# A change to a kernel

A Trainium2 kernel in raw Bass. Each change is traced through the code before it is run; then its result is given, and at the end why.

## The inputs

From the reference program:

~~~python
D_MODEL = 1024
BATCH = 1
SEQ = 512
DEPTH = 1
N_MIXERS = 2
N_ATTN_LAYERS = (DEPTH + N_MIXERS - 1) // N_MIXERS
N_FOURIER_LAYERS = DEPTH // N_MIXERS
N_DIFF_HEADS = 8
DIFF_HEAD_DIM = D_MODEL // N_DIFF_HEADS // 2
DIFF_V_DIM = 2 * DIFF_HEAD_DIM
Q_BLOCK = 128
N_FOURIER_GROUPS = 4
FOURIER_GROUP_DIM = D_MODEL // N_FOURIER_GROUPS
N_EXPERT_GROUPS = 4
EXPERTS_PER_GROUP = 4
N_EXPERTS = N_EXPERT_GROUPS * EXPERTS_PER_GROUP
EXPERT_TOP_K = 2
D_EXPERT = D_MODEL // 2
N_ADA = 6
ADA_INIT_SCALE = 0.5
EPS = 1e-6
DEPTH_2 = 2
N_ATTN_HEADS = 8
HEAD_DIM = D_MODEL // 16
ATTN_DIM = N_ATTN_HEADS * HEAD_DIM
FORGET_BIAS_MEAN = 3.0
POOL_WINDOWS = (2, 4, 8, 16)
N_POOL_GROUPS = len(POOL_WINDOWS)
POOL_GROUP_DIM = D_MODEL // 8
POOL_DIM = N_POOL_GROUPS * POOL_GROUP_DIM
EVEN_IN_DIM = 3 * ATTN_DIM + N_ATTN_HEADS + POOL_DIM
EVEN_MIX_DIM = ATTN_DIM + POOL_DIM
CONV_DIM = D_MODEL
CONV_WIDTH = 31
D_FF = 2816
FFN_CONV_WIDTH = 3
N_EVEN = (DEPTH_2 + 1) // 2
def setup_inputs(seed=0):
    out = dict(first_inputs(seed))
    for name, value in second_inputs(seed + 1).items():
        if name != "x":
            out[name + "_2"] = value
    return out
def setup_inputs(seed=0):
    import zlib
    import numpy as np
    out = dict(_drawn_inputs(seed))
    spreads = {}
    factors = {'norm_mix': 5.969,
     'norm_ffn': 4.306,
     'attn_lam_q1': 200.0,
     'attn_lam_k1': 53.16,
     'attn_lam_q2': 8.0,
     'attn_lam_k2': 8.0,
     'attn_subln': 6.316,
     'router_group_b': 8.0,
     'router_expert_b': 8.0,
     'even_q_norm_g_2': 6.118,
     'even_k_norm_g_2': 4.964,
     'odd_dw_b_2': 3.254,
     'odd_ln_b_2': 6.627,
     'ffn_conv_b_2': 3.172}
    for name, (base, spread) in spreads.items():
        noise = np.random.default_rng([zlib.crc32(name.encode()), seed]).standard_normal(out[name].shape)
        drawn = base * np.exp(spread * noise) if base else spread * noise
        out[name] = __import__('jax').numpy.asarray(drawn.astype(out[name].dtype))
    for name, factor in factors.items():
        out[name] = (out[name] * factor).astype(out[name].dtype)
    return out
~~~

## The kernel

This version passes the check below. Parts that the changes do not touch are left out, as marked.

~~~python
from contextlib import ExitStack
import concourse.bass as bass
from concourse import mybir
F32 = mybir.dt.float32
F32R = mybir.dt.float32r
I32 = mybir.dt.int32
U32 = mybir.dt.uint32
ALU = mybir.AluOpType
ACT = mybir.ActivationFunctionType
AX = mybir.AxisListType
P = 128
T = 512
NT = T // P
D = 1024
KC = D // P
H = 8
# ... lines 17 to 22 left out
FC = FF // P
WIN = (2, 4, 8, 16)
TAPS = 31
SLOTS = 4
AHEAD = 2
RING = 12
# ... lines 29 to 31 left out
PHASE = 56
MEAN = 6
EPS = 1e-6
BIG = 1e30
LAST_FIRST = [KC - 1, KC - 2] + list(range(KC - 2))
# ... lines 37 to 45 stand in the diff
SPREAD_AFTER = {15: 4, 16: 5, 18: 6, 19: 7}
OUT_BANKS = (3, 5, 1, 7, 3, 5, 1, 7)
OUT_EARLY = {22: ((0, 4), (1, 4)), 23: ((0, 5), (1, 5)), 24: ((0, 0), (1, 0), (2, 4)), 25: ((0, 1), (1, 1), (2, 5)),
             26: ((2, 0), (2, 1), (0, 6), (1, 6)), 27: ((2, 6), (0, 2), (1, 2), (2, 2)),
             28: ((3, 4), (3, 5), (3, 0), (3, 1)), 29: ((0, 7), (1, 7), (2, 7), (3, 6)), 30: ((3, 2), (3, 7))}
class Cols:
    def __init__(self, widths):
        self.at, self.n = {}, 0
        for name, w in widths:
            self.at[name] = (self.n, w)
            self.n += w
    def __getitem__(self, name):
        a, w = self.at[name]
# ... lines 59 to 67 left out
class Stream:
    def __init__(self, sem, name, src, raw, hi, lo, loaded=None, before=0):
        self.src, self.raw, self.hi, self.lo = src, raw, hi, lo
        self.loaded = [sem(f"{name}_loaded{s}") for s in range(SLOTS)] if loaded is None else loaded
        self.before = before
        self.hi_done = sem(f"{name}_hi_done")
        self.lo_done = sem(f"{name}_lo_done")
        self.used = sem(f"{name}_used")
    def load(self, sp, i, c, src_i=None):
        s = c % SLOTS
        j = i if src_i is None else src_i
        src = self.src[j:j + 1, s] if isinstance(j, int) else self.src[bass.ds(j, 1), s]
        sp.wait_ge(self.lo_done, i * SLOTS + (c + 1))
        sp.dma_start(self.raw[:, s, :], src).then_inc(self.loaded[s], 16)
    def split_hi(self, act, i, c):
        s = c % SLOTS
        act.wait_ge(self.loaded[s], i * 16 + (self.before + 16 * (c // SLOTS + 1)))
        act.wait_ge(self.used, i * SLOTS + (c + 1))
        act.activation(self.hi[:, s, :], self.raw[:, s, :], ACT.Copy).then_inc(self.hi_done, 1)
    def split_lo(self, dve, i, c):
        s = c % SLOTS
        dve.wait_ge(self.hi_done, i * SLOTS + (c + 1))
        dve.tensor_tensor(self.lo[:, s, :], self.raw[:, s, :], self.hi[:, s, :].bitcast(F32),
                          ALU.subtract).then_inc(self.lo_done, 1)
# ... lines 92 to 98 left out
class ExpertStream:
    def __init__(self, sem, src, ring, hi, lo, loaded):
        self.src, self.ring, self.hi, self.lo = src, ring, hi, lo
        self.loaded = loaded
        self.hi_done = sem("m_hi_done")
        self.lo_done = sem("m_lo_done")
        self.used = sem("m_used")
    def load(self, sp, base, i, c):
        sp.wait_ge(self.lo_done, base + (c + 1))
        src = self.src[i:i + 1, c] if isinstance(i, int) else self.src[bass.ds(i, 1), c]
        sp.dma_start(self.ring[:, c], src).then_inc(self.loaded[c][0], 16)
    def split_hi(self, act, base, lap, c):
        loaded, before = self.loaded[c % RING]
        act.wait_ge(loaded, lap * 16 + (before + 16 * (c // RING + 1)))
        act.wait_ge(self.used, base + (c + 1))
        act.activation(self.hi[c % PARTS_M], self.ring[:, c % RING], ACT.Copy).then_inc(self.hi_done, 1)
    def split_lo(self, dve, base, c):
        dve.wait_ge(self.hi_done, base + (c + 1))
        dve.tensor_tensor(self.lo[c % PARTS_M], self.ring[:, c % RING], self.hi[c % PARTS_M].bitcast(F32),
                          ALU.subtract).then_inc(self.lo_done, 1)
# ... lines 119 to 124 left out
def build(nc, a, out):
    ctx = ExitStack()
    with ctx:
        def sb(name, shape, dt=F32, stack=ctx):
            return stack.enter_context(nc.sbuf_tensor(name, shape, dt))
        def sem(name):
            return ctx.enter_context(nc.semaphore(name))
# ... lines 132 to 183 left out
        with ExitStack() as st:
# ... lines 185 to 198 left out
            r_kept = const[:, CONST["before"].start:CONST["before"].start + T]
            sel = const[:, CONST["before"].start:CONST["dist"].stop].rearrange("p (h c) -> p h c", h=H)
            pt2 = sb("pt2", [P, 2, NT, P], stack=st)
            fl = sb("fl", [P, 5, NT * H], stack=st)
            cq, fix16 = o_std, o_r.rearrange("p t h -> p (t h)").rearrange("p (n c) -> p n c", n=2)
            gain_q = o_ssq[:, 0, 0:1]
        with ExitStack() as st:
            gv_hi = sb("gv_hi", [P, FC, T], F32R, stack=st)
            gv_lo = sb("gv_lo", [P, FC, T], F32R, stack=st)
# ... lines 208 to 222 stand in the diff
                pos_of = sb("pos_of", [P, 2, NT, NE], stack=st2)
                first_of = sb("first_of", [P, NT, P], F32R, stack=st2)
                pos_first = sb("pos_first", [P, P], stack=st2)[:, 0:NT]
                sb("h_tok_at", [P, KC * T - 2 * NT * NE * (FIELDS + 1) - T - P], stack=st2)
                h_tok = sb("h_tok", [P, NT, D], stack=st2)
            y_tok = sb("y_tok", [P, 2, NT, D], stack=st)
            e_x0 = sb("e_x0", [P, D], stack=st)
# ... lines 230 to 266 left out
        ps = ctx.enter_context(nc.psum_tensor("ps", [P, 8, T], F32))
        SSQ, RB = 7, 6
# ... lines 269 to 287 left out
        def C(name, i=0, w=None):
            s = CONST[name]
            return const[:, s] if w is None else const[:, s.start + i:s.start + i + w]
        def PR(name, i=0, w=None):
            s = PARAM[name]
            return param[:, s] if w is None else param[:, s.start + i:s.start + i + w]
        def PR_at(name, i, per=1, off=0):
            s = PARAM[name]
            at = i * per + (s.start + off)
            return param[:, at:at + 1] if isinstance(i, int) else param[:, bass.ds(at, 1)]
        sa = Stream(sem, "a", a["w_a"], raw, w_hi, w_lo)
        def sems(names):
            return [sem(n) for n in names.split()]
        in_const, in_x, in_x1, in_param, in_c = sems("in_const in_x in_x1 in_param in_c")
        in_ada = [sem(f"in_ada{f}") for f in range(KC)]
        in_late = [sem(f"in_late{s}") for s in range(SLOTS)]
        sb_ = Stream(sem, "b", a["w_b"], raw, w_hi, w_lo, in_late, 16 * KC)
        fetched = [sem(f"fetched{s}") for s in range(2)]
        sm = ExpertStream(sem, a["w_m"], ring, [w_hi[:, s] for s in range(SLOTS)] + [m_hi[:, s] for s in range(PARTS_M - SLOTS)],
# ... lines 307 to 309 left out
        ones_done, cond_done = sems("ones_done cond_done")
        ada_step, mod_done, rb_copied = sems("ada_step mod_done rb_copied")
        late_done = sem("late_done")
        x_new, sq_done, sq_free = sems("x_new sq_done sq_free")
        std_done, rstd_done, rms_step, rb_done = sems("std_done rstd_done rms_step rb_done")
        t_done, hhi_done, hlo_done = sems("t_done hhi_done hlo_done")
        acc_free, v_mm, v_out = sems("acc_free v_mm v_out")
        lam_step, lam_mm, lam_e = sems("lam_step lam_mm lam_e")
        hd_ready, s_ready, s_free, nm_ready, exp_ready = sems("hd_ready s_ready s_free nm_ready exp_ready")
        r_ready, c_ready, a_ready = sems("r_ready c_ready a_ready")
        tr_ready, pt_ready, o_ready, o_copied, o_squared = sems("tr_ready pt_ready o_ready o_copied o_squared")
        o_std_done, o_r_done, o_scaled, o_tr = sems("o_std_done o_r_done o_scaled o_tr")
        h_turned, h_tok_done, shift_done, h_stored, router_mm = sems("h_turned h_tok_done shift_done h_stored router_mm")
        wr_step, bias_mm, gain_diag_done, shift_in, std_split = sems("wr_step bias_mm gain_diag_done shift_in std_split")
        route, route_sel, route_exp, rounds_done = sems("route route_sel route_exp rounds_done")
        onehot_done, slots_done, slot_idx, iota_done, idx_ready = sems("onehot_done slots_done slot_idx iota_done idx_ready")
        first_turned, first_hi, first_lo = lam_mm, bias_mm, wr_step
        e_turned, e_hi_done, e_lo_done = sems("e_turned e_hi_done e_lo_done")
        silu_done, hid_done, hid_turned, hid_hi_done, hid_lo_done = sems(
            "silu_done hid_done hid_turned hid_hi_done hid_lo_done")
        y_evicted, scattered, y_free, y_added, y_turned = sems("y_evicted scattered y_free y_added y_turned")
        y_loaded = in_ada
        out_sem = sem("out_sem")
        w2_in, b_sq, b_ms, b_ln, b_rt, qk_new = sems("w2_in b_sq b_ms b_ln b_rt qk_new")
        v2_done, zeroed, u2_done = sems("v2_done zeroed u2_done")
        wf_hi_done, f_mm, f_copied = lam_e, v_mm, cond_done
        wf_done = sem("wf_done")
        f_step, f_exp = sems("f_step f_exp")
        negc_done, glu_zero = ones_done, rb_copied
        sel_done = sem("sel_done")
        c_stored, c_spread = in_c, y_loaded
        win_step, mix_step, mixed_done, pool_mm = sems("win_step mix_step mixed_done pool_mm")
        g_ck, g_nck, g_s, g_free, g_nm, g_exp, g_r, g_p = sems(
            "g_ck g_nck g_s g_free g_nm g_exp g_r g_p")
        g_tr, g_pt, g_o, g_hi, g_lo = sems("g_tr g_pt g_o g_hi g_lo")
# ... lines 345 to 351 stand in the diff
        @block.sync
        def _(sp):
            sp.dma_start(cond[:], a["c"]).then_inc(in_c, 16)
            sp.dma_start(x[:, 0:KC // 2], a["x"][0]).then_inc(in_x, 16)
# ... lines 356 to 358 left out
            for f in range(KC):
                sp.dma_start(ada[:, f], a["ada_a"][f]).then_inc(in_ada[f], 16)
                if f < SLOTS:
                    sa.load(sp, 0, f)
# ... lines 363 to 383 left out
            sp.dma_start(shift_read[:], s_dram.broadcast_to([P, D])).then_inc(shift_in, 16)
# ... lines 385 to 415 left out
            sp.dma_start(w_pool[:], a["w_pool"]).then_inc(w2_in, 16)
            sp.dma_start(w_f[:], a["w_f"]).then_inc(w2_in, 16)
            def spread_neg_c(h):
                if h >= 4:
                    sp.wait_ge(g_free, 2 * NT * (h // 2 - 1))
                sp.dma_start(nck[:, h % 4], c_dram[h:h + 1].broadcast_to([P, T])).then_inc(c_spread[h % 4], 16)
            for c in range(SLOTS, 5 * SLOTS):
                sb_.load(sp, c // SLOTS, c % SLOTS)
                if c == Q2 + 4 + SLOTS:
                    sp.wait_ge(negc_done, 1 + 1)
                    sp.dma_start(c_dram, negc[0:H]).then_inc(c_stored, 16)
                    sp.wait_ge(c_stored, 16 + 16)
                    for h in range(1, 4):
# ... lines 429 to 435 stand in the diff
                sp.wait_ge(x_new, 6 * KC + n + 1)
                sp.dma_start(out[:, m], x[:, m]).then_inc(out_sem, 16)
            sp.wait_ge(out_sem, 16 * KC)
        @block.scalar
        def _(act):
            norm = [0]
            def rms_square(n, j, k, ready=None, src=x, sem=x_new):
                if j == 0:
                    sqrt_table()
                if ready is not None:
                    act.wait_ge(sem, ready + j + 1)
                act.wait_ge(sq_free, KC * n + j + 1)
                act.activation(tmp[:, j % 4], src[:, k], ACT.Square).then_inc(sq_done, 1)
            def squares_of_both(ready):
                for j, k in enumerate(LAST_FIRST):
                    act.wait_ge(x_new, ready + j + 1)
                    act.wait_ge(sq_free, KC * 2 + max(4, 2 * j - 2))
                    act.activation(tmp[:, j % 4], x[:, k], ACT.Square).then_inc(sq_done, 1)
            def sqrt_table():
                act.activation(scrap[:, 0:1], ones[:, 0:1], ACT.Sqrt)
            def rms_squares(n, ready=None, src=x, order=range(KC), sem=x_new):
                for j, k in enumerate(order):
                    rms_square(n, j, k, ready, src, sem)
            def gained_hi(k, f, ready):
                act.wait_ge(x_new, ready + k + 1)
                act.activation(h_hi[:, k], x[:, k], ACT.Copy, scale=PR("ffn_norm", f * KC + k, 1)).then_inc(hhi_done, 1)
# ... lines 462 to 471 left out
            def rms_std(n):
                act.wait_ge(sq_free, 4 + KC * (n + 1))
                act.activation(std, ps[:, sum_bank(n), 0:P], ACT.Sqrt, bias=C("eps"), scale=1.0 / D).then_inc(std_done, 1)
            def hi_parts(at, bias=None, after={}):
                for k in range(KC):
                    act.wait_ge(t_done, at + k + 1)
                    if bias is None:
                        ins = act.activation(h_hi[:, k], tmp[:, k % 4], ACT.Copy)
                    else:
                        ins = act.activation(h_hi[:, k], tmp[:, k % 4], ACT.Identity, bias=bias(k))
                    ins.then_inc(hhi_done, 1)
# ... lines 483 to 490 left out
            for k in range(KC):
# ... lines 492 to 494 left out
                act.activation(tmp[:, k % 4], x[:, k], ACT.Square).then_inc(sq_done, 1)
# ... lines 496 to 498 left out
            for k in range(KC):
                act.wait_ge(t_done, k + 1)
                act.activation(h_hi[:, k], tmp[:, k % 4], ACT.Identity, bias=mod[:, k:k + 1]).then_inc(hhi_done, 1)
                sa.split_hi(act, 0, k + 1)
            def stage_bias(h):
                if h >= 2:
                    act.wait_ge(s_free, NT * (h - 1))
                act.activation(hd_bias[:, h % 2], C("dist"), ACT.Copy, scale=C("slope", h, 1)).then_inc(hd_ready, 1)
# ... lines 507 to 512 left out
            for b in range(2 * NT):
# ... lines 514 to 518 left out
                act.activation(v[:, t, n * T:(n + 1) * T], ps[:, b], ACT.Copy).then_inc(v_out, 1)
# ... lines 520 to 525 left out
            def exps(g, half):
                act.wait_ge(nm_ready, g + 1)
                act.activation(at_p[:, g % 2 * 2 + half], at_p[:, g % 2 * 2 + half], ACT.Exp,
                               bias=at_nm[:, g % 2, half:half + 1],
# ... lines 530 to 547 left out
            def o_hi(h):
                act.wait_ge(o_tr, h + 1)
                act.activation(h_hi[:, h], ps[:, o_bank(h)], ACT.Copy, scale=subln[:, 0:1]).then_inc(hhi_done, 1)
# ... lines 551 to 599 left out
            for t in range(NT):
                act.wait_ge(h_turned, t + 1)
                act.activation(h_tok[:, t].rearrange("p (b c) -> p b c", b=2), ps[:, turned_at(t):turned_at(t) + 2], ACT.Copy,
                               scale=r_tok[:, t:t + 1]).then_inc(h_tok_done, 1)
# ... lines 604 to 683 left out
            def ln_qk(i, key):
                act.wait_ge(b_ms, 2 * i + key + 1)
                bank = SSQ if i else 2 + key
                act.activation(sq2[:, key], ps[:, bank], ACT.Ln, bias=C("eps")).then_inc(b_ln, 1)
            def exp_qk(i, key):
                act.wait_ge(b_ln, 2 * i + key + 1)
                act.activation(sq2[:, key], sq2[:, key], ACT.Exp, scale=-0.5).then_inc(b_rt, 1)
            def evict_u(i):
                sb_.multiplied(act, 0, U2 + 3 * i)
                act.activation(u2[:, i, 16:], ps[:, 1], ACT.Copy).then_inc(u2_done, 1)
            def pooled_hi(g):
                act.wait_ge(pool_mm, g + 1)
                act.activation(a_hi[:, NG + g], ps[:, SSQ], ACT.Copy, scale=PR("pool_scale", g, 1)).then_inc(hhi_done, 1)
            def first_neg_c():
                act.wait_ge(g_ck, 1)
                act.activation(nck[:, 0], ps[:, 0], ACT.Copy).then_inc(g_nck, 1)
# ... lines 700 to 711 left out
            def g_out_hi(both):
                i, q = both // NT, both % NT
                act.wait_ge(g_o, both + 1)
                act.activation(a_hi[:, i, q * P:(q + 1) * P], ps[:, RB, 0:P], ACT.Copy).then_inc(g_hi, 1)
            act.wait_ge(f_step, 2)
            act.activation(fl[:, 2], fl[:, 1], ACT.Exp, scale=-1.0).then_inc(f_exp, 1)
# ... lines 718 to 732 left out
            for g in range(GSTEPS):
                i, t = g // 8, g % 8
                more = i + 1 < H // 2
# ... lines 736 to 767 left out
            def ffn_act(f, n, t_at, i0, c0):
                rms_std(n)
                sb_.split_hi(act, i0, c0 + AHEAD)
                def up(it, first):
                    for c in range(SLOTS):
# ... lines 773 to 777 left out
                        act.activation(tmp[:, c], ps[:, c], ACT.Identity,
                                       scale=PR_at("ffn_w", it, 6, 3 * p + (f * 2 + val) * 3 * FC + 2),
                                       bias=PR_at("ffn_b", it, 2, p + (f * 2 + val) * FC)).then_inc(tap0, 1)
                        if val:
# ... lines 782 to 784 left out
                            at = slice(p, p + 1) if first else bass.ds(it * 2 + p, 1)
                            act.activation(gv_hi[:, at], tmp[:, c:c + 1], ACT.Copy).then_inc(ghi_done, 1)
                up(0, True)
                with act.Fori(1, 2 * FC // SLOTS) as it:
                    up(it, False)
                last = FC if f == 0 else FC - AHEAD
                i1, c1 = i0 + 2 * FC // SLOTS, c0
                with act.Fori(0, FC // SLOTS) as it:
                    for c in range(SLOTS):
                        sb_.split_hi(act, it + i1, c1 + c + AHEAD)
                for c in range(FC // SLOTS * SLOTS, last):
                    sb_.split_hi(act, i1, c1 + c + AHEAD)
            ffn_act(0, 4, 3 * KC, 6, 0)
            rms_squares(5, ready=4 * KC, order=LAST_FIRST)
# ... lines 799 to 832 stand in the diff
            for k in range(KC):
                act.wait_ge(t_done, 5 * KC + k + 1)
                act.activation(act_out[:, k], tmp[:, k % 4], ACT.Silu, bias=PR("ln_b", k, 1)).then_inc(ln_silu, 1)
                act.wait_ge(ln_silu, k + 1)
                act.activation(c_hi[:, k], act_out[:, k], ACT.Copy).then_inc(hhi_done, 1)
# ... lines 838 to 840 left out
        def _(pe):
            def rms_sum(n, k, src=None):
                pe.wait_ge(sq_done, KC * n + k + 1)
                sum_of(tmp[:, k % 4] if src is None else src[:, k], 0, k == 0, k == KC - 1, bank=sum_bank(n))
            def sum_of(sq, at, first, end, by=None, bank=SSQ):
# ... lines 846 to 849 left out
            def spread(rows, bank):
                for t in range(NT):
                    last = pe.matmul(ps[:, bank, t * P:(t + 1) * P], C("pick", t * P, P), rows, start=True, stop=True,
                                     skip_group_check=True)
# ... lines 854 to 867 left out
            def parts_made(k, at):
                pe.wait_ge(hlo_done, at + k + 1)
# ... lines 870 to 983 left out
            pe.matmul(ps[:, RB, LAM_AT:LAM_AT + 2], ones[0:DH, :], lam_prod[0:DH, :], start=True, stop=True,
                      skip_group_check=True).then_inc(lam_mm, 1)
# ... lines 986 to 1075 left out
            def slots_of(made):
                pe.wait_ge(onehot_done, made)
                for b in range(2 * NT):
                    last = pe.matmul(ps[:, SSQ, 0:NE * FIELDS], onehot[:, b // NT, b % NT],
                                     tok_table[:, b].rearrange("p e f -> p (e f)"), start=(b == 0), stop=(b == 2 * NT - 1),
                                     skip_group_check=True)
# ... lines 1082 to 1119 left out
            def expert_down(base, c0, n):
                pe.wait_ge(hid_lo_done, n + 2)
                pe.wait_ge(y_evicted, n + 1)
                for f in range(FEC):
                    sm.ready(pe, base, c0 + f)
                    for half in range(2):
                        hi, lo = sm.parts(c0 + f, half, T)
                        dst = ps[:, 5 + half]
# ... lines 1128 to 1169 left out
            for t in range(NT):
                pe.wait_ge(y_added, t + 1)
                for k in LAST_FIRST:
                    ins = pe.transpose(ps[:, k, t * P:(t + 1) * P], y_tok[:, 0, t, k * P:(k + 1) * P], C("ident"))
# ... lines 1174 to 1242 left out
            def running_sum():
                pe.wait_ge(f_step, 4)
                first = True
                for t in range(NT):
                    for j in range(t + 1):
                        last = pe.matmul(ps[:, RB, (NT + t) * H:(NT + t + 1) * H], C("upto") if j == t else ones[:],
                                         fl[:, 4, j * H:(j + 1) * H], start=first, stop=(j == t), skip_group_check=True)
                        first = False
# ... lines 1251 to 1268 left out
            def g_scores(both):
# ... lines 1270 to 1280 left out
                for j in range(2):
                    pe.matmul(ps[:, 2 * j, q * P:(q + 1) * P], C("ident"), C("causal"), start=False, stop=True,
                              skip_group_check=True).then_inc(g_s, 1)
# ... lines 1284 to 1336 left out
            for g in range(GSTEPS):
                i, t = g // 8, g % 8
                more = i + 1 < H // 2
# ... lines 1340 to 1367 left out
            def project(i, c0, x_at, norm, h_at=0):
                two_products(i, c0, 4, lambda k: h_at, src=(c_hi, c_lo))
                for m in range(2, KC):
                    sb_.ready(pe, i, c0 + m)
                    pe.wait_ge(x_new, x_at + m - 1)
# ... lines 1373 to 1376 left out
            def ffn_pe(f, n, h_at, i0, c0):
# ... lines 1378 to 1391 left out
                pe.wait_ge(x_new, (3 if f == 0 else 5) * KC + KC - 1)
# ... lines 1393 to 1411 left out
                def down(i, c, k, first, last_k):
                    sb_.ready(pe, i, c)
                    for m in LAST_FIRST:
                        last = product(ps[:, m], sb_.parts(c, m), None, first, last_k, gv_hi[:, k], gv_lo[:, k])
# ... lines 1416 to 1420 left out
                with pe.Fori(1, FC // SLOTS) as it:
                    for c in range(SLOTS):
                        down(it + i1, c0 + c, bass.ds(it * SLOTS + c, 1), False, False)
                for c in range(FC // SLOTS * SLOTS, FC):
                    down(i1, c0 + c, c, False, c == FC - 1)
            ffn_pe(0, 4, 3 * KC + NG, 6, 0)
# ... lines 1427 to 1444 stand in the diff
                for c in range(2 if first else 0, SLOTS):
                    sb_.ready(pe, it + 22, 2 + c)
                    pe.wait_ge(glu_done, it * 2 + (c // 2 + 1))
# ... lines 1448 to 1464 stand in the diff
            ffn_pe(1, 8, 6 * KC + NG, 28, 2)
        @block.vector
        def _(dve):
            def rms_spread(n, mean=False):
                if mean:
                    dve.wait_ge(sq_free, 4 + KC * (n + 1))
                    dve.tensor_scalar(rstd, ps[:, SSQ, 0:P], 1.0 / D, None, ALU.mult).then_inc(rstd_done, 1)
                else:
                    dve.wait_ge(std_done, n + 1 - (n > MEAN))
                    dve.reciprocal(rstd, std).then_inc(rstd_done, 1)
            def normalise(h_at, gain, bias=None, after={}):
                def chunk(k):
                    dve.scalar_tensor_tensor(out=tmp[:, k % 4], in0=x[:, k], scalar=gain(k), in1=ps[:, RB],
                                             op0=ALU.mult, op1=ALU.mult).then_inc(t_done, 1)
                def lo(k):
                    dve.wait_ge(hhi_done, h_at + k + 1)
                    if bias is None:
                        ins = dve.tensor_tensor(h_lo[:, k], tmp[:, k % 4], h_hi[:, k].bitcast(F32), ALU.subtract)
                    else:
                        ins = dve.scalar_tensor_tensor(out=h_lo[:, k], in0=tmp[:, k % 4], scalar=bias(k),
                                                       in1=h_hi[:, k].bitcast(F32), op0=ALU.add, op1=ALU.subtract)
                    ins.then_inc(hlo_done, 1)
# ... lines 1487 to 1500 left out
            dve.tensor_scalar(subln[:], PR("subln"), 1.0 - LAM_INIT, None, ALU.mult).then_inc(lam_step, 1)
# ... lines 1502 to 1509 left out
            for k in range(KC):
# ... lines 1511 to 1514 left out
                dve.scalar_tensor_tensor(out=scale1[:, k:k + 1], in0=mod[:, KC + k:KC + k + 1], scalar=1.0,
                                         in1=PR("norm_mix", k, 1), op0=ALU.add, op1=ALU.mult).then_inc(mod_done, 1)
                if k == 0:
                    dve.wait_ge(rb_done, 1)
                    dve.tensor_copy(rb_kept[:], ps[:, RB]).then_inc(rb_copied, 1)
# ... lines 1520 to 1825 left out
            dve.tensor_copy(sel[0:H, 0], const[0:H, CONST["ident"].start:CONST["ident"].start + 1].broadcast_to([H, P]))\
# ... lines 1827 to 1891 left out
            def g_out_lo(both):
                i, cols = both // NT, slice(both % NT * P, (both % NT + 1) * P)
                dve.wait_ge(g_hi, both + 1)
                dve.tensor_tensor(a_lo[:, i, cols], ps[:, RB, 0:P], a_hi[:, i, cols].bitcast(F32), ALU.subtract).then_inc(g_lo, 1)
# ... lines 1896 to 1900 left out
            for g in range(GSTEPS):
                i, t = g // 8, g % 8
                more = i + 1 < H // 2
# ... lines 1904 to 1929 left out
            for m in range(KC):
                sb_.multiplied(dve, 0, OUT2 + m)
                dve.tensor_tensor(x[:, m], ps[:, OUT_BANKS[m]], x[:, m], ALU.add).then_inc(x_new, 1)
# ... lines 1933 to 1935 left out
            def add_projected(i, c0, done=0):
                for m in range(KC):
# ... lines 1938 to 1940 left out
                    dve.tensor_tensor(x[:, m], ps[:, 4 + m % 2], x[:, m], ALU.add).then_inc(x_new, 1)
                    gained_lo(m, 1, 6 * KC + NG)
            def ffn_dve(f, n, h_at, i0, c0):
# ... lines 1944 to 1947 left out
                dve.tensor_copy(r_kept, ps[:, RB]).then_inc(r_kept_done, 1)
                dve.wait_ge(r_kept_done, f + 1)
                def lo_part(it, p):
                    dve.wait_ge(ghi_done, it * 2 + (f * FC + p + 1))
                    at = slice(p, p + 1) if isinstance(it, int) else bass.ds(it * 2 + p, 1)
# ... lines 1953 to 1984 left out
                for n, m in enumerate(LAST_FIRST):
# ... lines 1986 to 1989 left out
                    dve.tensor_tensor(x[:, m], ps[:, m], x[:, m], ALU.add).then_inc(x_new, 1)
# ... lines 1991 to 1993 left out
            dve.memset(glu[:, :, 0:TAPS - 1], 0.0).then_inc(glu_zero, 1)
            dve.wait_ge(glu_zero, 1 + 1)
            dve.sem_inc(glu_done, 2)
            rms_spread(5)
            sb_.split_lo(dve, 22, 2 + AHEAD)
            dve.wait_ge(rb_done, 6)
            normalise(4 * KC + NG, lambda k: PR("odd_norm", k, 1))
            def at(ap, q):
                return ap[:, q:q + 1] if isinstance(q, int) else ap[:, bass.ds(q, 1)]
# ... lines 2003 to 2069 stand in the diff
            for k in range(KC):
                dve.tensor_tensor(conv[:, k], conv[:, k], ps[:, RB], ALU.subtract).then_inc(centred, 1)
            rms_spread(7)
            sb_.split_lo(dve, 26, 2 + AHEAD)
            dve.wait_ge(rb_done, 8)
            for k in range(KC + 2):
                if k < KC:
                    if k >= 4:
                        dve.wait_ge(ln_silu, k - 3)
                    dve.scalar_tensor_tensor(out=tmp[:, k % 4], in0=conv[:, k], scalar=PR("ln_g", k, 1), in1=ps[:, RB],
# ... lines 2080 to 2087 left out
        def _(pool):
            def settle(slot):
                return pool.tensor_tensor(pool_carrier[:, slot:slot + 1], C("one"), C("one"), ALU.mult)
            pool.sem_inc(idx_ready, 1)
            pool.sem_inc(y_free, 2)
            pool.wait_ge(x_new, 1)
# ... lines 2094 to 2118 left out
            def scattered_to(r, e):
                pool.wait_ge(scattered, r * (16 * NE) + e * 16 + 16)
                settle(2).then_inc(y_free, 1)
            with pool.Fori(0, n_rounds) as r:
                pool.wait_ge(slot_idx, r * 3 + 3)
                done = r * (2 * NE - 1)
# ... lines 2125 to 2145 left out
            def window(g, d):
                n, w = g * (g + 1) // 2 + d, 2 ** d
                src = u2[:, g] if d == 0 else win[:, g] if (g - d) % 2 else win_tmp[:]
                dst = win_tmp[:] if (g - d) % 2 else win[:, g]
# ... lines 2150 to 2154 left out
                pool.tensor_tensor(dst[:, 2 * w - 1:], src[:, 2 * w - 1:], src[:, w - 1:16 + T - w], ALU.add)\
                   .then_inc(win_step, 1)
            for g in range(NG):
                for d in range(g + 1):
                    window(g, d)
            pool.wait_ge(x_new, 5 * KC)
# ... lines 2161 to 2175 stand in the diff
def constants():
    import numpy as np
    p = np.arange(P)[:, None]
    c = np.arange(P)[None, :]
    f = np.zeros((P, CONST.n), np.float32)
    f[:, CONST["ident"]] = p == c
    f[:, CONST["before"]] = p < c
    f[:, CONST["upto"]] = p <= c
    f[:, CONST["dist"]] = np.abs(p - (np.arange(2 * T - P)[None, :] - (T - P)))
    f[:, CONST["causal"]] = np.where(c <= p, 0.0, -BIG)
    f[:, CONST["iota"]] = c
    f[:, CONST["slope"]] = -2.0 ** (-8.0 * np.arange(1, H + 1) / H)
# ... lines 2188 to 2223 left out
def kernel(**inputs):
# ... lines 2225 to 2248 left out
    arrays = {
        "const": constants(),
        "param": par,
        "x": np.ascontiguousarray(g["x"][0].T.reshape(2, KC // 2, P, T).transpose(0, 2, 1, 3)),
        "c": np.ascontiguousarray(np.broadcast_to(g["c"].reshape(1, D), (P, D))),
        "ada_a": np.ascontiguousarray(ada[0:2].transpose(1, 2, 0, 3)),
        "ada_b4": np.ascontiguousarray(ada[2:6]).reshape(4 * KC, P, D),
        "w_a": np.concatenate([by_rows(w_in[:, 2 * D:], D),
                               by_heads(w_in[:, :D], w_in[:, D:2 * D]), by_columns(g["attn_w_out"][0])])
                 .reshape(-1, SLOTS, P, 1024),
        "w_r": np.concatenate([g["router_group_w"][0], g["router_expert_w"][0].reshape(D, NE)], 1)
                 .reshape(KC, P, NG + NE).transpose(1, 0, 2).copy(),
# ... lines 2261 to 2266 stand in the diff
    aps = {k: nc.dram_tensor(f"in_{k}", v.shape, mybir.dt.from_np(v.dtype), kind="ExternalInput").ap()
           for k, v in arrays.items()}
    out = nc.dram_tensor("out", (P, KC, T), F32, kind="ExternalOutput").ap()
    build(nc, aps, out)
    r = run(nc, [{f"in_{k}": v for k, v in arrays.items()}], core_ids=[0])
    y = r.results[0]["out"]
    return y.transpose(1, 0, 2).reshape(D, T).T.reshape(1, T, D)
~~~

## The check

Each version is built for the chip and then run in the instruction-level simulator with its race detector on. The run must end, and the outputs must be finite and agree with the reference within bounds. A version can fail by a data race, a semaphore race, a deadlock, NaN or inf, wrong values, a read of memory that it has not written, or a refusal by the build. The simulator fills memory that was never written with NaN and refuses most reads of bytes that still belong to an earlier tile. The race detector takes semaphore waits and drains, with what follows from them, as order. Queue order serves between TensorE's matmuls and transposes, except in the row-tile case below; on another engine it does not order a compute instruction's write after an earlier compute instruction's read, whatever the distance. It also counts as data races, when nothing orders them, two engines on one PSUM bank and 32-partition quadrant, reads included; two matmuls from different row tiles of one tiling mode into one bank and quadrant; and two Pool instructions in which different Q7 cores both read or both write the same 16 partitions, the cores being counted from each operand's start partition. A wait on an engine's compute instruction covers its earlier compute instructions. Most reads of SBUF or PSUM bytes last written under another tensor's name are refused, padding included.

## Change 1, to the kernel above

~~~diff
--- before.py
+++ after.py
@@ -37,9 +37,17 @@
 A_GROUPS = 32 // SLOTS
 STREAM_B = 180
 POOL_TAPS = 9
-PE_TAPS = 6
-DVE_TAPS = TAPS - POOL_TAPS - PE_TAPS
-LAST_MORE = 10
+SHIFTS = 4
+GROUPS = P // 32
+PE_SETS = 3
+NEXT_SETS = 5
+LAST_SETS = 6
+DVE_TAPS = TAPS - POOL_TAPS - SHIFTS * PE_SETS
+LAST_TAPS = TAPS - SHIFTS * LAST_SETS
+SPLIT_AT = (4, 6)
+LO_AT = (4, 7)
+ON_FRESH = (3, 5, 7, 9)
+CONV_I = 24
 LAM_INIT = 0.2
 Q2, K2, U2, OUT2 = 4, 5, 6, 16
 GSTEPS = NT * H
@@ -208,15 +216,16 @@
         with ExitStack() as st:
             with ExitStack() as st2:
                 act_out = sb("act_out", [P, KC, T], stack=st2)
-            diag_last = act_out[:, 0:4].rearrange("p a (b c) -> p (a b) c", c=P)
+            blocks = act_out[:].rearrange("p k (n c) -> p (k n) c", c=32)
             c_lo = sb("c_lo", [P, KC, T], F32R, stack=st)
             c_hi = sb("c_hi", [P, KC, T], F32R, stack=st)
             conv = sb("conv", [P, KC, T], stack=st)
             prod = sb("prod", [P, 4, T], stack=st)
             sig = sb("sig", [P, 2, T], stack=st)
             part = sb("part", [P, 2, T], stack=st)
-            diag = sb("diag", [P, 2, PE_TAPS, P], stack=st)
+            shifted = sb("shifted", [P, 2, GROUPS, SHIFTS * (LAST_SETS - 1) + T], stack=st)
             glu = sb("glu", [P, 2, TAPS - 1 + T], stack=st)
+            taps_w = sb("taps_w", [P, 32 + GROUPS * (PE_SETS * (KC - 2) + NEXT_SETS + LAST_SETS)], stack=st)
         with ExitStack() as st:
             with ExitStack() as st2:
                 tok_table = sb("tok_table", [P, 2 * NT, NE, FIELDS], F32R, stack=st2)
@@ -345,7 +354,9 @@
         tap0, tap1, conv_done, silu2, gv_done, ghi_done, glo_done, down_done = sems(
             "tap0 tap1 conv_done silu2 gv_done ghi_done glo_done down_done")
         z_done, r_kept_done = sems("z_done r_kept_done")
-        diag_done, diag_more, pe_taps, merged = sems("diag_done diag_more pe_taps merged")
+        pe_taps = sem("pe_taps")
+        taps_in, blocks_done = w2_in, sel_done
+        shifted_in = [sem(f"shifted_in{p}") for p in range(2)]
         sig_done, glu_done, dve_tap, prod_done, part_step, part_done, centred, ln_silu = sems(
             "sig_done glu_done dve_tap prod_done part_step part_done centred ln_silu")
         block = ctx.enter_context(nc.Block())
@@ -429,7 +440,31 @@
                         spread_neg_c(h)
                 if c in SPREAD_AFTER:
                     spread_neg_c(SPREAD_AFTER[c])
-            with sp.Fori(5, STREAM_B // SLOTS) as i:
+            with sp.Fori(5, CONV_I) as i:
+                for c in range(SLOTS):
+                    sb_.load(sp, i, c)
+            sp.wait_ge(x_new, 5 * KC)
+            sp.dma_start(taps_w[:], a["taps_w"]).then_inc(taps_in, 16)
+            def shift_rows_of(q, p, first, sets):
+                n = SHIFTS * (sets - 1) + T
+                sp.wait_ge(glu_done, q + 3)
+                for g in range(GROUPS):
+                    rows = glu[32 * g:32 * (g + 1), p, first:first + n]
+                    src = bass.AP(rows.tensor, rows.offset, [rows.ap[0], [1, SHIFTS], rows.ap[1]])
+                    sp.dma_start(shifted[:, p, g, 0:n], src).then_inc(shifted_in[p], 16)
+            def conv_loads(i, at, last):
+                for c in range(SLOTS):
+                    sb_.load(sp, i, c)
+                    if c % 2:
+                        p = c // 2
+                        sets = (NEXT_SETS, LAST_SETS)[p] if last else PE_SETS
+                        shift_rows_of(at * 2 + p, p, 0 if last and p else POOL_TAPS, sets)
+            with sp.Fori(0, KC // 2 - 1) as at:
+                i = at + CONV_I
+                sp.lower_val(i)
+                conv_loads(i, at, False)
+            conv_loads(CONV_I + KC // 2 - 1, KC // 2 - 1, True)
+            with sp.Fori(CONV_I + KC // 2, STREAM_B // SLOTS) as i:
                 for c in range(SLOTS):
                     sb_.load(sp, i, c)
             for n, m in enumerate(LAST_FIRST):
@@ -799,34 +834,31 @@
             rms_std(5)
             sb_.split_hi(act, 22, 2 + AHEAD)
             hi_parts(4 * KC)
-            def conv_act(it, first):
+            def conv_act(it, first, last=False):
                 for c in range(SLOTS):
-                    if c or not first:
-                        sb_.split_hi(act, it + 22, 2 + c + AHEAD)
+                    if first and c == 1:
+                        sb_.split_hi(act, 22, 2 + c + AHEAD)
                     if c % 2:
                         p = c // 2
                         sb_.multiplied(act, it + 22, 2 + c)
                         act.wait_ge(glu_done, it * 2 + (p + 1))
                         act.activation(sig[:, p], ps[:, c], ACT.Sigmoid).then_inc(sig_done, 1)
-                        act.wait_ge(pe_taps, it * 2 + (p + 1))
-                        for j in range(PE_TAPS):
-                            act.activation(diag[:, p, j], C("ident"), ACT.Copy,
-                                           scale=PR_at("dw_w", it, 2 * TAPS, p * TAPS + POOL_TAPS + j))\
-                               .then_inc(diag_done, 1)
+                        if last and p:
+                            continue
                         act.wait_ge(glu_done, it * 2 + (2 + p + 1))
-                        act.activation(part[:, p], glu[:, p, 0:T], ACT.Copy,
+                        act.activation(part[:, p], glu[:, p, 0:T], ACT.Identity, bias=PR_at("dw_b", it, 2, p),
                                        scale=PR_at("dw_w", it, 2 * TAPS, p * TAPS)).then_inc(prod_done, 1)
                         for j in range(1, POOL_TAPS):
+                            if j in SPLIT_AT:
+                                sb_.split_hi(act, it + 22, 2 + c + 3 + SPLIT_AT.index(j))
                             n = p * (POOL_TAPS - 1) + j - 1
                             act.wait_ge(part_step, it * (2 * POOL_TAPS - 2) + (n + 1))
                             act.activation(prod[:, n % 4], glu[:, p, j:j + T], ACT.Copy,
                                            scale=PR_at("dw_w", it, 2 * TAPS, p * TAPS + j)).then_inc(prod_done, 1)
-            for j in range(LAST_MORE):
-                act.activation(diag_last[:, j], C("ident"), ACT.Copy,
-                               scale=PR("dw_w", (KC - 1) * TAPS + POOL_TAPS + PE_TAPS + j, 1)).then_inc(diag_more, 1)
             conv_act(0, True)
-            with act.Fori(1, KC // 2) as it:
+            with act.Fori(1, KC // 2 - 1) as it:
                 conv_act(it, False)
+            conv_act(KC // 2 - 1, False, True)
             rms_squares(7, ready=0, src=conv, sem=centred)
             rms_std(7)
             sb_.split_hi(act, 26, 2 + AHEAD)
@@ -1427,18 +1459,19 @@
             pe.wait_ge(x_new, 4 * KC + 2)
             rms_sums(5)
             pe.wait_ge(x_new, 5 * KC)
-            def taps(q, p):
-                pe.wait_ge(glu_done, q + 3)
-                pe.wait_ge(diag_done, (q + 1) * PE_TAPS)
+            def taps(it, p, last=False):
+                q = it * 2 + p
+                sets = (NEXT_SETS, LAST_SETS)[p] if last else PE_SETS
+                at = GROUPS * (PE_SETS * min(q, KC - 2) + (NEXT_SETS if q == KC - 1 else 0))
+                pe.wait_ge(shifted_in[p], it * (16 * GROUPS) + 16 * GROUPS)
                 pe.wait_ge(sq_done, q + (MEAN * KC - 1))
-                more = LAST_MORE if isinstance(q, int) and q == KC - 1 else 0
-                if more:
-                    pe.wait_ge(diag_more, more)
-                for j in range(PE_TAPS + more):
-                    by = diag[:, p, j] if j < PE_TAPS else diag_last[:, j - PE_TAPS]
-                    last = pe.matmul(ps[:, 4 + p], by, glu[:, p, POOL_TAPS + j:POOL_TAPS + j + T],
-                                     start=(j == 0), stop=(j == PE_TAPS + more - 1), skip_group_check=True)
-                last.then_inc(pe_taps, 1)
+                pe.wait_ge(blocks_done, 1 + (2 if last else 1))
+                for n in range(sets):
+                    for g in range(GROUPS):
+                        done = pe.matmul(ps[32 * g:32 * (g + 1), 4 + p], blocks[:, at + (g * sets + n)],
+                                         shifted[:, p, g, SHIFTS * n:SHIFTS * n + T], start=(n == 0), stop=(n == sets - 1),
+                                         skip_group_check=True, tile_position=(0, 32 * g))
+                done.then_inc(pe_taps, 1)
             def chunk_pair(it, first):
                 if first:
                     two_products(22, 2, 0, lambda k: 4 * KC + NG)
@@ -1448,17 +1481,17 @@
                     for k in range(KC):
                         last = product(ps[:, c], sb_.parts(2 + c, k), k, k == 0, k == KC - 1)
                     last.then_inc(sb_.used, 1)
-                    if c == 0 and not first:
-                        taps(it * 2 - 1, 1)
-                    if c == 2:
-                        taps(it * 2, 0)
+                    if c == 1:
+                        taps(it - 1, 1)
+                    if c == 3:
+                        taps(it, 0, it == KC // 2 - 1)
             pe.sem_inc(pe_taps, 2)
             chunk_pair(0, True)
-            with pe.Fori(1, KC // 2) as it:
+            for it in range(1, KC // 2):
                 chunk_pair(it, False)
-            taps(KC - 1, 1)
             for k in range(KC - 2):
                 rms_sum(MEAN, k, conv)
+            taps(KC // 2 - 1, 1, True)
             rms_sums(MEAN, src=conv, first=KC - 2)
             rms_sums(7)
             project(26, 2, 5 * KC, 8, 5 * KC + NG)
@@ -2003,67 +2036,78 @@
             def taps_dve(it, p):
                 q = it * 2 + p
                 own, fresh = ps[:, 4 + p:5 + p], ps[:, RB:RB + 1]
+                before = {}
+                dve.wait_ge(pe_taps, q + 3)
                 for n in range(DVE_TAPS):
-                    j = POOL_TAPS + PE_TAPS + n
-                    src = glu[:, p:p + 1, j:j + T]
-                    w = PR_at("dw_w", it, 2 * TAPS, p * TAPS + j)
-                    if n >= 2:
-                        dve.wait_ge(dve_tap, q * DVE_TAPS + (n - 1))
-                    if n == 0:
-                        ins = dve.tensor_scalar(fresh, src, w, PR_at("dw_b", it, 2, p), ALU.mult, ALU.add)
-                    else:
-                        if n == 1:
-                            dve.wait_ge(pe_taps, q + 3)
-                        acc = own if n % 2 else fresh
-                        dst = at(conv, q) if n == (DVE_TAPS - 1) // 2 * 2 else acc
-                        ins = dve.scalar_tensor_tensor(out=dst, in0=src, scalar=w, in1=acc, op0=ALU.mult, op1=ALU.add)
-                    ins.then_inc(dve_tap, 1)
+                    j = TAPS - DVE_TAPS + n
+                    on = n in ON_FRESH
+                    if on in before:
+                        dve.wait_ge(dve_tap, q * DVE_TAPS + (before[on] + 1))
+                    elif on:
+                        dve.wait_ge(part_done, q + 3)
+                    acc = fresh if on else own
+                    src = part[:, p:p + 1] if on and on not in before else acc
+                    if n in LO_AT:
+                        sb_.split_lo(dve, it + 22, 2 + p * 2 + 6 + LO_AT.index(n))
+                    dve.scalar_tensor_tensor(out=at(conv, q) if n == ON_FRESH[-1] else acc, in0=glu[:, p:p + 1, j:j + T], scalar=PR_at("dw_w", it, 2 * TAPS, p * TAPS + j),
+                                             in1=src, op0=ALU.mult, op1=ALU.add).then_inc(dve_tap, 1)
+                    before[on] = n
+                dve.wait_ge(dve_tap, (q + 1) * DVE_TAPS)
+                dve.tensor_tensor(at(conv, q), at(conv, q), own, ALU.add).then_inc(sq_done, 1)
+            def next_taps():
+                q, p = KC - 2, 0
                 dve.wait_ge(part_done, q + 3)
-                dve.wait_ge(dve_tap, (q + 1) * DVE_TAPS)
-                dve.tensor_tensor(own, own, part[:, p:p + 1], ALU.add).then_inc(merged, 1)
-                dve.wait_ge(merged, q + 1)
-                dve.tensor_tensor(at(conv, q), at(conv, q), own, ALU.add).then_inc(sq_done, 1)
+                dve.scalar_tensor_tensor(out=conv[:, q], in0=glu[:, p, TAPS - 2:TAPS - 2 + T], scalar=PR("dw_w", q * TAPS + TAPS - 2, 1),
+                                         in1=part[:, p], op0=ALU.mult, op1=ALU.add).then_inc(dve_tap, 1)
+                dve.wait_ge(pe_taps, q + 3)
+                dve.scalar_tensor_tensor(out=ps[:, 4], in0=glu[:, p, TAPS - 1:TAPS - 1 + T], scalar=PR("dw_w", q * TAPS + TAPS - 1, 1),
+                                         in1=ps[:, 4], op0=ALU.mult, op1=ALU.add).then_inc(dve_tap, 1)
+                dve.wait_ge(dve_tap, q * DVE_TAPS + 2)
+                dve.tensor_tensor(conv[:, q], conv[:, q], ps[:, 4], ALU.add).then_inc(sq_done, 1)
             def last_taps():
-                q, p, own, fresh = KC - 1, 1, ps[:, 5], (ps[:, RB], ps[:, 0])
-                count = DVE_TAPS - LAST_MORE
-                for n in range(count):
-                    j = TAPS - count + n
+                q, p, before = KC - 1, 1, (KC - 2) * DVE_TAPS + 2
+                fresh = ps[:, RB], ps[:, 4]
+                dve.wait_ge(sq_done, MEAN * KC + KC - 1)
+                for n in range(LAST_TAPS):
+                    j = TAPS - LAST_TAPS + n
                     src, w, acc = glu[:, p, j:j + T], PR("dw_w", q * TAPS + j, 1), fresh[n % 2]
                     if n >= 2:
-                        dve.wait_ge(dve_tap, q * DVE_TAPS + (n - 1))
-                        ins = dve.scalar_tensor_tensor(out=conv[:, q] if n == count - 2 else acc, in0=src, scalar=w, in1=acc,
+                        dve.wait_ge(dve_tap, before + n - 1)
+                        ins = dve.scalar_tensor_tensor(out=conv[:, q] if n == LAST_TAPS - 1 else acc, in0=src, scalar=w, in1=acc,
                                                        op0=ALU.mult, op1=ALU.add)
                     elif n:
                         ins = dve.tensor_scalar(acc, src, w, None, ALU.mult)
                     else:
                         ins = dve.tensor_scalar(acc, src, w, PR("dw_b", q, 1), ALU.mult, ALU.add)
                     ins.then_inc(dve_tap, 1)
-                dve.wait_ge(dve_tap, q * DVE_TAPS + count)
+                dve.wait_ge(dve_tap, before + LAST_TAPS)
                 dve.tensor_tensor(conv[:, q], conv[:, q], fresh[1], ALU.add).then_inc(dve_tap, 1)
-                dve.wait_ge(part_done, q + 3)
-                dve.wait_ge(dve_tap, q * DVE_TAPS + count + 1)
-                dve.tensor_tensor(conv[:, q], conv[:, q], part[:, p], ALU.add).then_inc(merged, 1)
+                dve.wait_ge(dve_tap, before + LAST_TAPS + 1)
                 dve.wait_ge(pe_taps, q + 3)
-                dve.wait_ge(merged, q + 1)
-                dve.tensor_tensor(conv[:, q], conv[:, q], own, ALU.add).then_inc(sq_done, 1)
-            def conv_pair(it, first):
+                dve.tensor_tensor(conv[:, q], conv[:, q], ps[:, 5], ALU.add).then_inc(sq_done, 1)
+            def conv_pair(it, first, last=False):
                 for c in range(SLOTS):
-                    if c or not first:
-                        sb_.split_lo(dve, it + 22, 2 + c + AHEAD)
+                    if first and c == 1:
+                        sb_.split_lo(dve, 22, 2 + c + AHEAD)
                     if c % 2:
                         p = c // 2
                         q = it * 2 + p
                         dve.wait_ge(sig_done, q + 1)
                         dve.wait_ge(part_done, q + 1)
-                        dve.wait_ge(pe_taps, q + 1)
                         dve.tensor_tensor(glu[:, p, TAPS - 1:], ps[:, c - 1], sig[:, p], ALU.mult).then_inc(glu_done, 1)
-                        if p:
+                        if first and p == 0:
+                            for n in range(2):
+                                sb_.split_lo(dve, 22, 2 + 4 + n)
+                        if last and p:
+                            next_taps()
+                        elif p:
                             taps_dve(it, 0)
                         elif not first:
                             taps_dve(it - 1, 1)
             conv_pair(0, True)
-            with dve.Fori(1, KC // 2) as it:
+            with dve.Fori(1, KC // 2 - 1) as it:
                 conv_pair(it, False)
+            conv_pair(KC // 2 - 1, False, True)
             last_taps()
             rms_spread(MEAN, mean=True)
             dve.wait_ge(rb_done, MEAN + 1)
@@ -2161,15 +2205,33 @@
             settle(0)
             pool.sem_inc(part_done, 2)
             pool.sem_inc(part_step, 4)
-            with pool.Fori(0, KC // 2) as it:
+            pool.wait_ge(taps_in, 32 + 16)
+            settle(2)
+            n = GROUPS * PE_SETS * (KC - 2)
+            for at, many in ((0, n), (n, GROUPS * (NEXT_SETS + LAST_SETS))):
+                shape = [P, many, 32]
+                pool.tensor_tensor(blocks[:, at:at + many], taps_w[:, 0:32].unsqueeze(1).broadcast_to(shape),
+                                   taps_w[:, 32 + at:32 + at + many].unsqueeze(2).broadcast_to(shape), ALU.mult).then_inc(blocks_done, 1)
+            def summed(it, p):
+                for j in range(1, POOL_TAPS):
+                    n = p * (POOL_TAPS - 1) + j - 1
+                    pool.wait_ge(prod_done, it * (2 * POOL_TAPS) + (p * POOL_TAPS + j + 1))
+                    pool.wait_ge(part_step, it * (2 * POOL_TAPS - 2) + (n + 4))
+                    pool.tensor_tensor(part[:, p], prod[:, n % 4], part[:, p], ALU.add).then_inc(part_step, 1)
+                pool.wait_ge(part_step, it * (2 * POOL_TAPS - 2) + (p * (POOL_TAPS - 1) + (POOL_TAPS - 1) + 4))
+                settle(p).then_inc(part_done, 1)
+            with pool.Fori(0, KC // 2 - 1) as it:
                 for p in range(2):
-                    for j in range(1, POOL_TAPS):
-                        n = p * (POOL_TAPS - 1) + j - 1
-                        pool.wait_ge(prod_done, it * (2 * POOL_TAPS) + (p * POOL_TAPS + j + 1))
-                        pool.wait_ge(part_step, it * (2 * POOL_TAPS - 2) + (n + 4))
-                        pool.tensor_tensor(part[:, p], prod[:, n % 4], part[:, p], ALU.add).then_inc(part_step, 1)
-                    pool.wait_ge(part_step, it * (2 * POOL_TAPS - 2) + (p * (POOL_TAPS - 1) + (POOL_TAPS - 1) + 4))
-                    settle(p).then_inc(part_done, 1)
+                    summed(it, p)
+            summed(KC // 2 - 1, 0)
+def tap_blocks(w):
+    import numpy as np
+    p, c = np.arange(P)[:, None], np.arange(32)[None, :]
+    w = w.reshape(TAPS, KC, GROUPS, 32)
+    def of(q, first, sets):
+        return w[first:first + SHIFTS * sets, q].reshape(sets, SHIFTS, GROUPS, 32).transpose(3, 1, 2, 0).reshape(P, -1)
+    return np.concatenate([(p // SHIFTS == c).astype(np.float32)] + [of(q, POOL_TAPS, PE_SETS) for q in range(KC - 2)]
+                          + [of(KC - 2, POOL_TAPS, NEXT_SETS), of(KC - 1, 0, LAST_SETS)], 1)
 def columns(v):
     import numpy as np
     return np.ascontiguousarray(np.reshape(v, (-1, P)).T)
@@ -2261,6 +2323,7 @@
         "w_m": expert_blocks(g["expert_w_gate"][0], g["expert_w_up"][0], g["expert_w_down"][0]),
         "w_pool": np.ascontiguousarray(g["even_w_pool_2"][0].transpose(1, 0, 2)),
         "w_f": np.ascontiguousarray(g["even_w_in_2"][0][:, 3 * T:3 * T + H].reshape(KC, P, H).transpose(1, 0, 2)),
+        "taps_w": tap_blocks(g["odd_dw_w_2"][0].reshape(TAPS, D)),
         "w_b": stream_b(g),
     }
     nc = bacc.Bacc("TRN2", target_bir_lowering=False, num_devices=1)
~~~

### Trace

1. Hunks in order.
 - Constants: 4 shifts, 4 groups, sets 3/5/6, DVE_TAPS = 31-9-12 = 10, LAST_TAPS = 7.
 - Allocation: `diag` goes. `blocks` views `act_out`; `shifted` and `taps_w` are new.
 - Semaphores: `taps_in` = `w2_in`, `blocks_done` = `sel_done`, two `shifted_in`; `diag_done`, `diag_more` and `merged` go.
 - Sync: a `taps_w` load, and DMAs from `glu` to `shifted` between weight loads.
 - Scalar: splits move into the tap loop, bias goes into `part`, and q=7 is skipped.
 - Tensor: `taps` on 32-column tiles, banks 4/5, loop unrolled.
 - Vector: new `taps_dve`, `next_taps`, `last_taps`.
 - Pool: builds `blocks`, then makes 7 sums.
 - Host: `tap_blocks`.

2. Space. `gv_hi` and `gv_lo` take 2*22*512*4 = 90112 B in a sibling stack that has closed. The conv stack is 3*16384 + 8192 + 4096 + 4096 + 17024 + 4336 + 592 = 87488 B, so it stays below its sibling. `blocks` holds 4096/32 = 128 blocks, of which 4*(18+5+6) = 116 are used.

3. Who used those bytes before? The first FFN's down products read `gv_hi`/`gv_lo` on TensorE. Both Pool and sync wait `x_new` at 5*KC, which the vector adds raise after those products. The `shifted` DMAs wait `glu_done`, later still. `blocks` is written and read under `act_out`; Silu rewrites it only after q=7's `pe_taps` has passed through the norm.

4. Tap arithmetic. The DMA puts `glu[32g+r, first+s+u]` on partition 4r+s. `tap_blocks` transposes to (32, 4, G, sets), so partition 4r+s, column g*sets+n, holds tap first+4n+s of channel 32g+r, and the pattern `p // SHIFTS == c` sends it to column r. Set n reads from 4n. This agrees. Offsets: q=6 starts at 72, q=7 at 92, the end is 116.
 Coverage: q≤5 has taps 0-8 in `part`, 9-20 on TensorE, 21-30 on vector. q=6 has 0-8, 9-28, 29-30. q=7 has 0-23 and 24-30. Bias enters once: through `part` for q≤6, through `tensor_scalar` for q=7.

5. Bounds. Source ends are 9+3+520 = 532, 9+3+528 = 540 and 3+532 = 535, within 542. The widest `shifted` row is exactly 532. The source's second dimension steps one element inside the partition, and dim 0 alone carries partitions, as the Trainium skill's SBUF page demands. Shapes [32, 4, n] and [128, n] hold equal counts; whether the builder wants equal ranks is not printed.

6. TensorE tiles. K=128, M=32, outputs at 32g with `tile_position=(0, 32 * g)`: one row tile, four column tiles. By the skill's PSUM page `start` clears only the bank and quadrants written, so the four interleaved groups in one bank keep their own bits. Both operands are F32.

7. Weight order. Call (22,2) r0. Scalar splits r3, then r(2q+4) and r(2q+5) in block q, ending with r16, r17 at q=6. Vector does r3, then r4, r5 after glu 0, then r(2q+6), r(2q+7) in `taps_dve` q: q=0 gives r6, r7; q=3 gives r12, r13; q=5 gives r16, r17. The next split is (26,4) = r18. Nothing is skipped or doubled.

8. Can sync's in-order queue deadlock? Before shifting q it loads r(2q+6), r(2q+7), which need lo parts of r(2q+2), r(2q+3). Those come in `taps_dve` q-2, ahead of glu q. At q=0 they are r2, r3, at q=1 r4, r5, both early.
 TensorE's `taps` q follows product r(2q+3). Glu q+1 needs exactly that product, and `taps_dve` q comes after glu q+1. The hi parts it wants, r(2q+6) and r(2q+7), come from scalar block q+1, which waits only for glu q+1, `used` r(2q+2), r(2q+3), and Pool. At the end, r16, r17 need r12, r13 used, before `taps(2, 1)`. There is no cycle.

9. Is `glu` rewritten under a DMA read? Glu q+2 follows `taps_dve` q, whose `pe_taps` ≥ q+3 follows TensorE's `shifted_in` wait of it*64+64. All four DMAs must land for that total. This also covers the removed `pe_taps` wait before glu. `shifted` is refilled after glu q+2, hence after TensorE read it. Scalar's reads are covered by `part_done` q+3, vector's by `dve_tap` (q+1)*10.

10. `taps_dve` chains. Own bank: n = 0,1,2,4,6,8; RB: n = 3,5,7,9. Each successor waits for its predecessor's count, for example n=5 for q*10+4. n=3 reads `part` after `part_done` q+3. Each instruction has at most one PSUM tensor. Does scalar overwrite `part` early? It waits for glu q+2, behind the vector's full tap count.

11. Banks. TensorE rewrites 4+p after `sq_done` q+47 = 48+(q-2)+1. `next_taps` leaves `dve_tap` at 62; `before` is 62. `last_taps` waits `sq_done` 55 before taking bank 4, while TensorE fills bank 5 and sums in 7. Bank 5 is read after `pe_taps` 10 (2 seeded plus 8). `n=6` writes `conv`, leaving bank 4 complete at n=5. The bank-4 projection comes behind later norms.

12. Pool counts. Six sums in the loop plus one give `part_done` 9, which `next_taps` wants; glu 7 wants 8. `prod_done` steps by 18 and `part_step` by 16 per pair, for three pairs, matching the loop. `taps_in` wants 32+16, all three loads on it. `blocks_done` wants 2, then 3, given one earlier `sel_done` increment, whose line is not printed.

13. Zero columns of `glu`: the memset finishes (`glu_zero` wait) before `sem_inc(glu_done, 2)`, so both the DMAs and scalar see them.

14. No printed line yields a fault. The riskiest new access is sync's DMA read of `glu` against its rewrite two chunks later; `dve.wait_ge(pe_taps, q + 3)` closes it through TensorE's `shifted_in` wait. Residual doubt rests on the builder's view of the unequal DMA shapes and the unprinted `sel_done` count. The forecast is a pass.

Verdict before the run: it passes the check (chance of passing: 82 in 100).

### Result

The version passed the check. It also gave the right result on a Trainium2 chip.

## Why change 1 passed

A near version read memory that it had not written, or went out of bounds:

~~~text
RuntimeError: Attempt to read data for sbuf tensor act_out (id: 69) accessed memory that's potentially conflicting with
  - gv_hi (line 137, 
~~~

From that version to this one:

~~~diff
--- before.py
+++ after.py
@@ -2208,6 +2208,6 @@
             pool.wait_ge(taps_in, 32 + 16)
             settle(2)
-            n = GROUPS * PE_SETS * (KC - 1)
-            for at, many in ((0, n), (n, GROUPS * LAST_SETS)):
+            n = GROUPS * PE_SETS * (KC - 2)
+            for at, many in ((0, n), (n, GROUPS * (NEXT_SETS + LAST_SETS))):
                 shape = [P, many, 32]
                 pool.tensor_tensor(blocks[:, at:at + many], taps_w[:, 0:32].unsqueeze(1).broadcast_to(shape),
~~~

The easiest place to break is the coverage of `blocks`, which views `act_out` on bytes that `gv_hi` held earlier. Pool must write every block that TensorE reads. For the last chunk `taps` starts at `at` = 4*(3*6 + 5) = 92 and reads `at + (g * sets + n)` with six sets, so up to 115.

Pool now writes `n = GROUPS * PE_SETS * (KC - 2)` = 72 blocks, then `GROUPS * (NEXT_SETS + LAST_SETS)` = 44, which makes 116. The 148 columns of `taps_w` (32 + 116) feed them. TensorE waits for the first write on chunks 0 to 5, and for both on the last two through `pe.wait_ge(blocks_done, 1 + (2 if last else 1))`.

The near version wrote 12*7 = 84 and then 24, so 108. Blocks 108 to 115 were unwritten: group 2's sets 4 and 5 and all six of group 3, for the last chunk. Its message says a read of `act_out` conflicts with `gv_hi`; that the read is this matmul operand is likely, since only Pool's counts differ. The semaphore counts were the same in both, so no wait could expose the shortage. The deciding rule is the check's: most reads of bytes last written under another tensor's name are refused.

The trace in hindsight. The forecast was right. Steps 2 and 4 set the read side, "116 are used" and "the end is 116", which recount. No step added up Pool's writes, 72 + 44 = 116, so the real risk was only half closed; step 12 checked just the increments.

Step 8 is false where the hi parts' block "waits only for glu q+1, `used` r(2q+2), r(2q+3), and Pool": `split_hi` also has `act.wait_ge(self.loaded[s], ...)`. Those loads stand before shift q, so no cycle follows. Its "`taps` q follows product r(2q+3)" also fails at q=7: `taps(KC // 2 - 1, 1, True)` stands before `project(26, 2, ...)`, which uses r16 and r17. That adds no cycle either, since no glu 8 exists.

Step 3's order of `x_new` after the down products, step 11's "sums in 7" and step 12's earlier `sel_done` increment rested on left-out lines. The pass settles step 5's doubt about unequal DMA shapes and the `sel_done` count.

To carry over. When the number of sets per chunk changes in a table that one engine builds in several writes, add up the written block ranges and compare them with the highest index the reader forms. A correct completion count does not show that the ranges cover the table, least of all in a view over reused bytes.
